# A change to a kernel

A Trainium2 kernel in raw Bass. Each change is traced through the code before it is run; then its result is given, and at the end why.

## The inputs

From the reference program:

~~~python
D_MODEL = 1024
BATCH = 1
SEQ = 256
DEPTH = 2
MEM_LEN = 256
XA_HEADS = 4
XA_HEAD_DIM = D_MODEL // XA_HEADS
D_FF = 256 * ((8 * D_MODEL // 3 + 255) // 256)
BRANCH_W = D_MODEL // 2
S5_GROUP = 16
S5_GROUPS = BRANCH_W // S5_GROUP
S5_STATE = 64
LRU_HEADS = 8
LRU_HEAD_DIM = BRANCH_W // LRU_HEADS
LRU_CONV = 4
LRU_C = 8.0
RW_HEAD_DIM = 64
RW_HEADS = BRANCH_W // RW_HEAD_DIM
RW_DECAY_RANK = 64
RW_A_RANK = 64
RW_GATE_RANK = 128
RW_COLS = 3 * BRANCH_W + RW_DECAY_RANK + RW_A_RANK + RW_GATE_RANK
N_BRANCH = 3
IN_COLS = BRANCH_W + 2 * BRANCH_W + RW_COLS + N_BRANCH * D_MODEL
IN_SPLITS = [BRANCH_W, 2 * BRANCH_W, 3 * BRANCH_W, 3 * BRANCH_W + RW_COLS]
RW_SPLITS = [BRANCH_W, 2 * BRANCH_W, 3 * BRANCH_W, 3 * BRANCH_W + RW_DECAY_RANK,
             3 * BRANCH_W + RW_DECAY_RANK + RW_A_RANK]
ALPHA = (2 * DEPTH) ** 0.25
BETA = (8 * DEPTH) ** -0.25
LN_EPS = 1e-5
RW_GN_EPS = 64e-5
kernel_name = "hybrid_s5_rglru_rwkv7_deepnorm_trunk"
~~~

The reference program's inputs, by name, type and shape:

~~~text
x: float32 [1, 256, 1024]
mem: float32 [1, 256, 1024]
ffn1_wg: float32 [2, 1024, 2816]
ffn1_wu: float32 [2, 1024, 2816]
ffn1_wd: float32 [2, 2816, 1024]
ln1_g: float32 [2, 1024]
ln1_b: float32 [2, 1024]
w_in: float32 [2, 1024, 6400]
s5_lam_re: float32 [2, 32, 64]
s5_lam_im: float32 [2, 32, 64]
s5_log_dt: float32 [2, 32]
s5_b_re: float32 [2, 32, 64, 16]
s5_b_im: float32 [2, 32, 64, 16]
s5_c_re: float32 [2, 32, 16, 64]
s5_c_im: float32 [2, 32, 16, 64]
s5_d: float32 [2, 512]
s5_glu_w1: float32 [2, 512, 1024]
s5_glu_w2: float32 [2, 512, 1024]
lru_conv_w: float32 [2, 4, 512]
lru_conv_b: float32 [2, 512]
lru_wa: float32 [2, 8, 64, 64]
lru_ba: float32 [2, 512]
lru_wx: float32 [2, 8, 64, 64]
lru_bx: float32 [2, 512]
lru_lambda: float32 [2, 512]
lru_w_out: float32 [2, 512, 1024]
rw_mu: float32 [2, 1792]
rw_w0: float32 [2, 512]
rw_w_up: float32 [2, 64, 512]
rw_a0: float32 [2, 512]
rw_a_up: float32 [2, 64, 512]
rw_g_up: float32 [2, 128, 512]
rw_k_k: float32 [2, 512]
rw_k_a: float32 [2, 512]
rw_r_k: float32 [2, 8, 64]
rw_ln_g: float32 [2, 512]
rw_ln_b: float32 [2, 512]
rw_w_out: float32 [2, 512, 1024]
mix_w_out: float32 [2, 1024, 1024]
ln2_g: float32 [2, 1024]
ln2_b: float32 [2, 1024]
xa_wq: float32 [2, 1024, 1024]
xa_wkv: float32 [2, 1024, 2048]
xa_wo: float32 [2, 1024, 1024]
ln3_g: float32 [2, 1024]
ln3_b: float32 [2, 1024]
ffn2_wg: float32 [2, 1024, 2816]
ffn2_wu: float32 [2, 1024, 2816]
ffn2_wd: float32 [2, 2816, 1024]
ln4_g: float32 [2, 1024]
ln4_b: float32 [2, 1024]
~~~

## The kernel

This version passes the check below. Parts that the changes do not touch are left out, as marked.

~~~python
from contextlib import ExitStack
import concourse.bass as bass
import numpy as np
from concourse import mybir
ALU = mybir.AluOpType
ACT = mybir.ActivationFunctionType
AX = mybir.AxisListType
F32 = mybir.dt.float32
F32R = mybir.dt.float32r
P = 128
D = 1024
T = 256
M = 256
# ... lines 14 to 17 left out
ND = D // P
# ... lines 19 to 33 left out
SPLIT = 3
# ... lines 35 to 46 left out
ROWS_B = [(f"ln{n}_{x}", ND) for n in range(4) for x in "gb"]
# ... lines 48 to 51 left out
    at, where = start, {}
# ... lines 53 to 82 left out
def ffn_items(i):
    out = []
    for j in range(NF // 2):
        out += [(f"g{i}", j), (f"u{i}", j)]
        if i == 0 and j == 8:
            out.append(("cT", 0))
        if i == 0 and j == 1:
            out.append(("rowsT", 0))
        if j >= 1:
            out.append((f"d{i}", j - 1))
    return out + [(f"d{i}", NF // 2 - 1)]
def plan():
    zs = [("z", j) for j in (0, 1, 6, 7, 8, 9, 10, 11, 12, 2, 3, 4, 5)]
    mid = [("gate", j) for j in range(4)] + [("w1", 0), ("w2", 0), ("w1", 1), ("w2", 1)]
    mid += [("gate", j) for j in range(4, 8)] + [("lru", 0), ("lru", 1)] + [("gate", j) for j in range(8, 12)]
    mid += [("memT", 0)] + [("k", j) for j in range(4)] + [("v", 0), ("rw", 0), ("rw", 1), ("v", 1)]
    mid += [("mix", j) for j in range(4)] + [("v", 2), ("v", 3)]
    zs = [zs[0], ("k0", 0)] + zs[1:6] + [("s5o", 0)] + zs[6:8] + [("s5o", 1)] + zs[8:10] + [("s5o", 2)] + zs[10:] + [("s5o", 3)]
    out = ffn_items(0) + [("bT", 0)] + zs + mid + [("q", j) for j in range(4)] + [("attn", h) for h in range(XH)]
    return out + [("wo", j) for j in range(4)] + ffn_items(1)
BANKS_OF = {"rowsT": 1, "memT": 4, "cT": 2, "bT": 4, "k0": 1, "s5o": 1, "g0": 2, "u0": 2, "g1": 2, "u1": 2, "z": 1, "gate": 1, "w1": 2, "w2": 2,
            "lru": 2, "rw": 2, "k": 1, "v": 1, "q": 1, "attn": 1}
# ... lines 105 to 110 stand in the diff
SQUARE = ("w1", "w2", "lru", "rw")
POOL_LO = [(_kind, 0, _m) for _kind in ("g0", "g1", "z") for _m in range(2)]
SPLIT_AT = {}
LO_AT = {}
for _n, _x in enumerate(PIECES * L):
    if _x[:2] not in PLAIN:
        _who = "pool" if _x in POOL_LO and _n != 1 else "dve"
# ... lines 118 to 124 stand in the diff
    with ExitStack() as ctx:
        cursor = [(nc.sbuf_base + 63) // 32 * 32]
        def sb(name, n, dtype=F32):
            t = nc.alloc_sbuf_tensor_at(name, [P, n], dtype, offset=cursor[0])
            cursor[0] += 4 * n
            return t, cursor[0] - 4 * n
        def rounded(name, place, at, *dims):
            n = 1
            for d in dims:
                n *= d
            return view(nc.alloc_sbuf_tensor_at(name, [P, n], F32R, offset=place + 4 * at), 0, *dims)
        per_layer, layer = {}, [0]
        def sem(name, n=None):
            s = nc.alloc_semaphore(name)
            per_layer[s.name] = n
            return s
        def at(s, n):
            return s, layer[0] * per_layer[s.name] + n
# ... lines 143 to 146 left out
        xT_t, _ = sb("xT", 2 * ND * T, F32R)
        reg_a, a_at = sb("region_a", 6144)
        reg_r, r_at = sb("region_r", 8192)
# ... lines 150 to 156 left out
        bT, _ = sb("s5_b", 2 * NW * P)
        cT, _ = sb("s5_c", 2 * NW * P)
        def view(region, at, *dims):
            n = 1
            for d in dims:
                n *= d
            v = region[:, at:at + n]
            if len(dims) == 1:
                return v
            names = "abcd"[:len(dims)]
            return v.rearrange(f"p ({' '.join(names)}) -> p {' '.join(names)}",
                               **{x: d for x, d in zip(names[1:], dims[1:])})
# ... lines 169 to 179 left out
        xtok = view(xtok_t, 0, NT, D)
        xT = [view(xT_t, i * ND * T, ND, T) for i in range(2)]
        xT_both = view(xT_t, 0, 2, ND, T)
        hT = [rounded("hT_hi", a_at, 0, 2 * HELD, T), rounded("hT_lo", w_at, 6144, 2 * HELD, T)]
        gates = view(reg_a, 0, ND, T)
        merged = view(reg_a, 2048, ND, T)
        BK = view(reg_a, 4096, NW, NC, 2, C)
        attn_p = view(reg_a, 0, XH, NT, M)
        attn_pT = view(reg_a, 2048, XH, 2, T)
        oT = [rounded("oT_hi", a_at, 4096, ND, T), rounded("oT_lo", w_at, 8192, ND, T)]
        cosT = view(reg_r, 0, NS, H)
        sinT = view(reg_r, 2048, NS, H)
        bT1 = reg_r[:, 4096:5120]
        cT1 = reg_r[:, 5120:6144]
        cN = [view(reg_r, 6144 + 512 * i, NW, P) for i in range(2)]
        k0T = view(reg_r, 7168, NW, 32)
        G = view(reg_r, 0, NQ * 2, P)
# ... lines 197 to 202 stand in the diff
        zu2 = view(reg_z, 0, NW, H, 2)
        zrw = view(reg_z, 1024, RWT, T + 1)
        V_AT = 1024 + 8 * (T + 1)
        LX_AT = 1024 + RWT * (T + 1)
        lx = view(reg_z, LX_AT, NW, T + 3)
        LY_AT = (LX_AT + NW * (T + 3) + 7) // 8 * 8
        ly = view(reg_z, LY_AT, NW, T)
        ly_r = [rounded("lru_y_hi", z_at, (LX_AT + 7) // 8 * 8, NW, T), rounded("lru_y_lo", z_at, LY_AT, NW, T)]
        memtok = view(reg_z, LX_AT, 2, D)
        b_raw = [view(reg_z, 256 * i, NS, 16) for i in range(2)]
        c_raw = [view(reg_z, 512 + 256 * i, NW, C) for i in range(2)]
        b_bd = [view(reg_a, 2048 + 512 * i, NW, P) for i in range(4)]
        c_bd = [view(reg_z, 2048 + 512 * i, NW, P) for i in range(2)]
        rot = [view(reg_z, 3072 + 1024 * i, NS // 2, H) for i in range(3)]
        prow = view(reg_z, 6144, 2, P)
        zu_r = [rounded("zu_hi", z_at, 2048, NW, T), rounded("zu_lo", z_at, 1024, NW, T)]
# ... lines 219 to 233 left out
        M_ = X_ = view(work, 5120, NQ, C)
        Usb = view(reg_a, 5120, NW, C)
        S0 = [view(reg_a, 5376 + 256 * i, NW, C) for i in range(2)]
        lnbc, lnbc0 = view(work, 0, 2, D), view(work, 6144, 2, D)
        sil = [view(work, 4096 + 512 * i, 512) for i in range(2)]
        htmp = [view(work, 5120 + 512 * i, 512) for i in range(2)]
        bt_tmp = [view(work, 8192 + 256 * i, NS, 16) for i in range(2)]
        c_tmp = [view(work, 8704 + 512 * i, NS, 32) for i in range(2)]
        xf = view(work, 6144, ND, T)
        qT = view(work, 4096, ND, T)
        yrw_r = [rounded("rwkv_y_hi", w_at, 6144, NW, T), rounded("rwkv_y_lo", w_at, 4096, NW, T)]
        merged_r = [rounded("merged_hi", w_at, 5120, ND, T), rounded("merged_lo", w_at, 7168, ND, T)]
        s5m = view(work, 0, 2, 2, 2, H)
        s5w = view(work, 1024, 2, 2, H)
        s5z = view(work, 1536, 2, 2, H)
        s5n = [[view(work, (2048, 6144)[i] + 1024 * b, 2, 2, 2, H) for b in range(2)] for i in range(2)]
# ... lines 250 to 255 stand in the diff
        def small_cols(name, n):
            col[name] = small[:, used[0]:used[0] + n]
            used[0] += n
            return col[name]
        stats = [small_cols(f"stats{t}", 12) for t in range(NT)]
        mv = [small_cols(f"mv{t}", 2) for t in range(NT)]
        vare = [small_cols(f"vare{t}", 1) for t in range(NT)]
        nbias = [small_cols(f"nbias{t}", 1) for t in range(NT)]
        rstd = [small_cols(f"rstd{t}", 1) for t in range(NT)]
        dt_, xr, rho, th, em, den = (small_cols(n, NS) for n in ("dt", "xr", "rho", "th", "em", "den"))
        ang, rnd, phi, s1, c1, aab = (small_cols(n, NS) for n in ("ang", "rnd", "phi", "s1", "c1", "aab"))
        nre, nim, fr, fi, t1, t2 = (small_cols(n, NS) for n in ("nre", "nim", "fr", "fi", "t1", "t2"))
        lbr, rho2, fr1, fi1 = (small_cols(n, NS) for n in ("lbr", "rho2", "fr1", "fi1"))
        dt_raw = small_cols("dt_raw", 2)
        u_, w_, w2_, pl = (small_cols(n, NW) for n in ("u", "w", "w2", "pl"))
# ... lines 271 to 279 left out
        def bank(b, *dims):
            names = "abcd"[:len(dims)]
            if len(dims) <= 1:
                return banks[b][:, :]
            return banks[b][:, :].rearrange(f"p ({' '.join(names)}) -> p {' '.join(names)}",
                                            **{x: d for x, d in zip(names[1:], dims[1:])})
        def rota(kind, j, b=0):
            return ROTA_AT[((kind, j), b)] % 4
# ... lines 288 to 298 left out
        s_piece = sem("piece_multiplied", len(PIECES))
# ... lines 300 to 391 left out
        s_Va = sem("rwkv_V_evac_act", 5)
        s_Vd = sem("rwkv_V_evac_dve", 5)
        s_U = sem("rwkv_U", 4)
        s_Ue = sem("rwkv_U_evac", 8)
        s_Sa = sem("rwkv_Sa", 4)
        s_Sae = sem("rwkv_Sa_evac", 4)
        s_Sn = sem("rwkv_state_product", 3)
        s_S = sem("rwkv_state", 3)
        s_y = sem("rwkv_y", 4)
        s_ye = sem("rwkv_y_evac", 8)
        s_mean = sem("rwkv_mean", 1)
        s_yc = sem("rwkv_centred", 1)
        s_ysq = sem("rwkv_centred_squared", 1)
        s_var = sem("rwkv_variance", 1)
        s_gnr = sem("rwkv_std", 1)
        s_yrw = sem("rwkv_gated", 1)
        s_yrwh = sem("rwkv_gated_hi", 1)
        s_yrwl = sem("rwkv_gated_lo", 1)
        s_gact = sem("gates_activated", 12)
        s_glu = sem("glu_sigmoid", 4)
        s_m = sem("merged_banks_read", 12)
        s_acc = sem("token_banks_multiplied", 12)
# ... lines 414 to 420 stand in the diff
        s_sc = sem("scores", 4)
        s_mx = sem("score_max", 4)
        s_ex2 = sem("softmax_exp", 4)
        s_pn = sem("softmax_normalised", 4)
        s_pT = sem("p_turned", 4)
        s_pTe = sem("p_turned_evac", 4)
        s_o = sem("o_product", 4)
        s_oe = sem("o_evac", 4)
        c_act, c_dve, c_pool = sem("act_chain"), sem("dve_chain"), sem("pool_chain")
        def sum_count(kind, j, m):
            return 4 * (int(kind[1]) * (NF // 2) + j) + (2 if kind[0] == "u" else 0) + m + 1
        def released(item, b):
            kind, j = item
            if kind in WIDE:
                return s_sum, sum_count(kind, j, b)
            if kind == "rowsT":
                return s_pcol, 1
            if kind == "cT":
                return s_bce, b + 1
            if kind == "bT":
                return s_bce, 2 + b + 1
            if kind == "k0":
                return s_bce, 7
            if kind == "s5o":
                return s_y5d, j + 1
            if kind == "memT":
                return s_memTl, b + 1
            if kind == "z":
                return s_z, ZORD.index(j) + 1
            if kind == "gate":
                return s_gact, j + 1
            if kind == "w2":
                return s_glu, 2 * j + b + 1
            if kind == "w1":
                return s_m, 2 * j + b + 1
            if kind == "lru":
                return s_m, 4 + 2 * j + b + 1
# ... lines 458 to 466 stand in the diff
                return s_oe, j + 1
            raise KeyError(kind)
        def source(l, kind, j, m):
            def rows(w, k0, nk, c0, n):
                part = w[l, bass.ds(k0 * P, nk * P), bass.ds(c0, n)]
                return part.rearrange("(k p) n -> p k n", p=P), nk, n
            if kind in SQUARE:
                w = {"w1": "s5_glu_w1", "w2": "s5_glu_w2", "lru": "lru_w_out", "rw": "rw_w_out"}[kind]
                return rows(io[w], 0, NW, 512 * j + 256 * m, 256)
            if kind in ("d0", "d1", "mix", "wo"):
                w = {"d0": "ffn1_wd", "d1": "ffn2_wd", "mix": "mix_w_out", "wo": "xa_wo"}[kind]
                return rows(io[w], j * 2 + m, 1, 0, D)
            if kind == "v":
                return rows(io["xa_wkv"], ND // 2 * m, ND // 2, D + 256 * j, 256)
            w, c0 = {"g0": ("ffn1_wg", 0), "u0": ("ffn1_wu", 0), "g1": ("ffn2_wg", 0), "u1": ("ffn2_wu", 0),
                     "z": ("w_in", 0), "gate": ("w_in", GATE0), "k": ("xa_wkv", 0),
                     "q": ("xa_wq", 0)}[kind]
            return rows(io[w], 0, ND, j * 256 + (c0 + P * m), P)
        def slot(ring, i, nk, cols):
            return ring[:, i * PIECE:i * PIECE + nk * cols].rearrange("p (k n) -> p k n", k=nk)
        def number(kind, j, m, l=None):
            return (layer[0] if l is None else l) * len(PIECES) + INDEX[(kind, j, m)]
# ... lines 489 to 496 left out
        def split_index(kind, j, m=1, ahead=0, l=None, further=True):
# ... lines 498 to 504 left out
        def done_chunk(eng, kind, j):
            eng.wait_ge(*at(s_piece, INDEX[(kind, j, 1)] + 1))
        class Steps:
            def __init__(self, eng, chain):
                self.eng, self.chain, self.n = eng, chain, {}
            def mark(self, ins, s):
                ins.then_inc(s, 1)
                self.n[s.name] = self.n.get(s.name, 0) + 1
                return self.n[s.name]
# ... lines 514 to 516 left out
        def parameter_rows(l):
# ... lines 518 to 522 left out
            for name, (r0, n) in PCOL_A.items():
# ... lines 524 to 530 left out
                elif name == "conv_w":
# ... lines 532 to 558 left out
        def _(sp):
# ... lines 560 to 562 left out
            def piece(l, n):
                kind, j, m = PIECES[n]
                n += l * len(PIECES)
                if n >= RAW:
                    sp.wait_ge(s_piece, n - RAW + 1)
# ... lines 568 to 592 left out
        def _(pe):
            mm = nc.tensor.matmul
            def claim(kind, j, b=0):
                r = ROTA_AT[((kind, j), b)]
                if r >= 4:
                    pe.wait_ge(*at(*released(*ROTA[r - 4])))
                elif layer[0]:
                    s, v = released(*max((x for x in ROTA if ROTA_AT[x] % 4 == r), key=ROTA_AT.get))
# ... lines 601 to 608 left out
            def mm3(o, a, b, first, last, **kw):
                mm(o, a[0], b[0], start=first, stop=False, **kw)
                mm(o, a[0], b[1], start=False, stop=False, **kw)
                return mm(o, a[1], b[0], start=False, stop=last, **kw)
            def half_chunk(kind, j, m, src, ready=None):
                if (kind, j) in PLAIN:
                    n = number(kind, j, m)
                    loaded(pe, n)
                    w, o = slot(raw, n % RAW, NW, 256), claim(kind, j, m)
                    for c in range(2):
                        for k in range(NW):
                            last = mm(o[:, c * T:(c + 1) * T], w[:, k, c * P:(c + 1) * P], src[:, k, :],
                                      start=(k == 0), stop=(k == NW - 1))
                elif kind in SQUARE:
                    o, w = claim(kind, j, m), take(kind, j, m)
                    for c in range(2):
# ... lines 625 to 637 stand in the diff
                                  skip_group_check=True)
                else:
                    if m == 0:
                        claim(kind, j)
                    o = banks[rota(kind, j)]
                    w = take(kind, j, m)
                    for i, k in enumerate(range(ND) if kind == "k" else (4, 5, 0, 1, 6, 7, 2, 3)):
                        if ready is not None and i % 2 == 0:
                            ready(k // 2)
                        last = mm3(o[:, m * T:(m + 1) * T], [x[:, k, :] for x in w], [x[:, k, :] for x in src],
                                   i == 0, i == ND - 1)
                last.then_inc(s_piece, 1)
            def first_chunk(kind, j, n):
                order, wide = (4, 5, 6, 7, 0, 1, 2, 3), kind in WIDE
                arriving = (4, 5, 0, 6, 1, 7, 2, 3)
                ws, os = [], []
                for m in range(2):
                    if wide or m == 0:
                        o = claim(kind, j, m)
                    os.append((o[:, 0:T], o[:, T:2 * T]) if wide else (o[:, m * T:(m + 1) * T],) * 2)
                    ws.append(take(kind, j, m))
                    for i, k in enumerate(arriving):
# ... lines 660 to 664 left out
                        for w in ws[m]:
                            mm(os[m][0], w[:, k, :], xT[0][:, k, :], start=((wide or m == 0) and i == 0 and w is ws[m][0]),
                               stop=(wide and i == ND - 1 and w is ws[m][1]), skip_group_check=True)
                for m in range(2):
                    for i, k in enumerate(order):
                        if m == 0 and i % 2 == 0:
                            pe.wait_ge(*at(s_xTd, 4 * n + i // 2 + 1))
                        last = mm(os[m][1], ws[m][0][:, k, :], xT[1][:, k, :], start=False,
                                  stop=(i == ND - 1), skip_group_check=True)
                    last.then_inc(s_piece, 1)
            def program_start(kind, j):
                order = (4, 5, 6, 7, 0, 1, 2, 3)
                pieces = [number(kind, j, m) for m in range(2)]
                his = [slot(ring_hi, SPLIT_AT[n] % SPLIT, ND, P) for n in pieces]
                os = [claim(kind, j, m) for m in range(2)]
                for m in range(2):
                    pe.wait_ge(s_hi, SPLIT_AT[pieces[m]] + 1)
                    for i, k in enumerate(order):
                        if m == 0 and i % 2 == 0:
                            pe.wait_ge(s_preA if k < 4 else s_preD, k // 2 % 2 + 1)
                        mm(os[m][:, 0:T], his[m][:, k, :], xT[0][:, k, :], start=(i == 0), stop=False,
                           skip_group_check=True)
                for m in range(2):
                    for i, k in enumerate(order):
                        if m == 0 and i % 2 == 0:
                            pe.wait_ge(s_preX, i // 2 + 1)
                        mm(os[m][:, T:2 * T], his[m][:, k, :], xT[1][:, k, :], start=False, stop=(i == ND - 1),
                           skip_group_check=True)
                for m in range(2):
                    lo = take(kind, j, m)[1]
                    for i, k in enumerate(order):
                        last = mm(os[m][:, 0:T], lo[:, k, :], xT[0][:, k, :], start=False, stop=(i == ND - 1),
                                  skip_group_check=True)
                    last.then_inc(s_piece, 1)
# ... lines 699 to 701 left out
            def token_piece(kind, j, m, src, first):
# ... lines 703 to 707 left out
                last.then_inc(s_piece, 1)
# ... lines 709 to 713 left out
            def token_last(kind, j, src):
                ws = [take(kind, j, m) for m in range(2)]
                for t in range(NT):
                    for h in range(2):
                        for m, w in enumerate(ws):
                            last = mm3(banks[4 + 2 * t + h][:, :], [x[:, held(kind, j) + m, t * P:(t + 1) * P] for x in src],
                                       [x[:, 0, 512 * h:512 * (h + 1)] for x in w], False, m == 1)
                            if t == 1 and h == 1:
                                last.then_inc(s_piece, 1)
                            elif m == 1:
                                last.then_inc(s_acc, 1)
            def ffn(i):
                for kind, j in ffn_items(i):
                    if kind[0] in "gu":
                        if kind == "g0" and j == 0 and layer[0] == 0:
                            program_start(kind, j)
                        elif kind[0] == "g" and j == 0:
# ... lines 731 to 733 left out
                    elif kind == "cT":
                        turn_bc("cT", (0, 1))
                    elif kind == "rowsT":
# ... lines 737 to 751 left out
            def last_bank():
                item = max((x for x in ROTA if ROTA_AT[x] % 4 == 0), key=ROTA_AT.get)
                pe.wait_ge(*at(*released(*item)))
                return banks[0]
            def ln_turn(n, between=None, idle=None):
# ... lines 757 to 763 left out
                for d in range(ND):
# ... lines 765 to 778 left out
            def turn_bc(kind, bs):
                for b in bs:
                    o, src = claim(kind, 0, b), (c_bd if kind == "cT" else b_bd)[b]
                    pe.wait_ge(*at(s_p3, b + 1 + (2 if kind == "bT" else 0)))
# ... lines 783 to 785 left out
            def s5_k0():
                o = claim("k0", 0)
                for t in range(NW):
                    for i in range(2):
                        for q in range(4):
                            c = slice(32 * q, 32 * q + 32)
                            last = mm(o[c, 32 * t:32 * t + 32], b_bd[i][:, t, c], view(cT, 512 * i, NW, P)[:, t, c],
                                      start=(t == 0 and i == 0), stop=(i == 1), skip_group_check=True)
# ... lines 794 to 807 left out
            for l in range(L):
                layer[0] = l
                ffn(0)
                turn_bc("bT", (0, 1))
                ln_turn(0, lambda: turn_bc("bT", (2, 3)))
# ... lines 813 to 818 left out
                def s5_in(t):
# ... lines 820 to 827 left out
                    for i in range(2):
                        for j, w in enumerate((bT1, bT)):
# ... lines 830 to 835 left out
                def s5_out(t):
# ... lines 837 to 841 left out
                    def term(j, at_k, n, w, c, i, stop=False):
                        for q in range(4):
                            r = slice(32 * q, 32 * q + 32)
                            last = mm(o[r, j, at_k:at_k + n], w[:, t, r], s5n[t % 2][q % 2][:, c, q // 2, i, 0:n],
                                      start=False, stop=stop, skip_group_check=True)
                        return last
                    for q in range(4):
                        r = slice(32 * q, 32 * q + 32)
                        mm(o[r, 0, :], k0T[r, t, :], zu2[r, t, :, 0], start=True, stop=False, skip_group_check=True)
                    for j in range(2):
                        at_k, n = (1, H - 1) if j == 0 else (0, H)
                        cr, ci = (view((cT1, cT)[j], 512 * i, NW, P) for i in range(2))
# ... lines 854 to 1045 left out
                for c in range(NC):
                    for h in range(8):
# ... lines 1048 to 1050 left out
                        last = mm(banks[4 + par][r, t * C:(t + 1) * C], G[:, 2 * q + par, 0:C], SV[:, c, h, :],
                                  start=(t == 0), stop=(c == 0), skip_group_check=True)
                    if c >= 1:
                        pe.wait_ge(*at(s_S, c))
                        for h in range(8):
                            t, par = h // 2, h % 2
                            r = slice(C * par, C * par + C)
                            last = mm(banks[4 + par][r, t * C:(t + 1) * C], AR[r, t, c, 0, :], S0[c % 2][r, t, :],
                                      start=False, stop=True, skip_group_check=True)
# ... lines 1060 to 1079 left out
                    for h in range(8):
# ... lines 1081 to 1084 left out
                        last = mm(o, SV[:, c, h, :], G[:, 2 * q + par, C:P], start=(t == 0), stop=(c == 0),
                                  skip_group_check=True)
                    if c >= 1:
                        for h in range(8):
                            t, par = h // 2, h % 2
                            r = slice(C * par, C * par + C)
                            last = mm(banks[5 - par][r, 256 + t * C:256 + (t + 1) * C], S0[c % 2][r, t, :],
                                      AR[r, t, c, 1, :], start=False, stop=True, skip_group_check=True)
                    last.then_inc(s_y, 1)
                pe.wait_ge(*at(s_memld, 16))
                os = [claim("memT", 0, b) for b in range(4)]
                for b in range(4):
                    for d in (2 * b, 2 * b + 1):
                        for t in range(2):
                            last = nc.tensor.transpose(os[b][:, (d % 2) * M + t * P:(d % 2) * M + (t + 1) * P],
# ... lines 1100 to 1105 left out
                def memory_values(j):
                    o = claim("v", j)
                    for m in range(2):
                        w = take("v", j, m)
                        for t in range(2):
                            for k in range(ND // 2):
                                last = mm3(o[:, t * 256:(t + 1) * 256],
                                           [x[:, ND // 2 * m + k, t * P:(t + 1) * P] for x in memT],
                                           [x[:, k, :] for x in w], m == 0 and t == 0 and k == 0,
                                           m == 1 and k == ND // 2 - 1, skip_group_check=True)
                        last.then_inc(s_piece, 1)
                def first_keys():
                    o, n = claim("k", 0)[:, 0:M], number("k", 0, 0)
                    pe.wait_ge(s_hi, SPLIT_AT[n] + 1)
                    hi = slot(ring_hi, SPLIT_AT[n] % SPLIT, ND, P)
                    for k in range(ND):
                        if k % 2 == 0:
                            pe.wait_ge(*at(s_memTe, k // 2 + 1))
                        mm(o, hi[:, k, :], memT[0][:, k, :], start=(k == 0), stop=False)
                    lo = take("k", 0, 0)[1]
                    for k in range(ND):
                        mm(o, lo[:, k, :], memT[0][:, k, :], start=False, stop=False)
                    for k in range(ND):
                        if k % 2 == 0:
                            pe.wait_ge(*at(s_memTl, k // 2 + 1))
                        last = mm(o, hi[:, k, :], memT[1][:, k, :], start=False, stop=(k == ND - 1))
                    last.then_inc(s_piece, 1)
                first_keys()
                half_chunk("k", 0, 1, memT)
                pe.wait_ge(*at(s_ysq, 1))
                for h in range(2):
                    last = mm(banks[6 + h][:, :], const("heads"), wk[1][:, 2 * h:2 * h + 2, :], start=True, stop=True)
                last.then_inc(s_var, 1)
                for j in range(1, 4):
                    by_channel("k", j, memT)
                memory_values(0)
                pe.wait_ge(*at(s_yrwl, 1))
                by_channel("rw", 0, yrw_r)
                by_channel("rw", 1, yrw_r)
                memory_values(1)
                pe.wait_ge(*at(s_gnr, 1))
                for j in range(4):
                    pe.wait_ge(*at(s_ml, j + 1))
                    by_token("mix", j, merged_r, j == 0, j == 3)
                memory_values(2)
                ln_turn(1)
                memory_values(3)
# ... lines 1153 to 1159 stand in the diff
                            last = mm(o[:, t * M:(t + 1) * M], qT[:, 2 * h + d, t * P:(t + 1) * P],
                                      kmT[:, 2 * h + d, :], start=(d == 0), stop=(d == 1))
                    last.then_inc(s_sc, 1)
                def turn_p(h):
                    pe.wait_ge(*at(s_pn, h + 1))
                    for t in range(NT):
                        for m in range(2):
                            last = nc.tensor.transpose(banks[rota("attn", h)][:, m * T + t * P:m * T + (t + 1) * P],
                                                       attn_p[:, h, t, m * P:(m + 1) * P], ident)
                    last.then_inc(s_pT, 1)
                def values(h):
                    pe.wait_ge(*at(s_pTe, h + 1))
                    for d in range(2):
                        for m in range(2):
                            last = mm(banks[rota("attn", h)][:, d * T:(d + 1) * T], vm[:, m, (2 * h + d) * P:(2 * h + d + 1) * P],
                                      attn_pT[:, h, m, :], start=(m == 0), stop=(m == 1))
# ... lines 1176 to 1208 left out
        def _(act):
            st = Steps(act, c_act)
            def f(o, i, func, **kw):
                return nc.scalar.activation(o, i, func, **kw)
            hi_at = [0]
            def hi_to(kind, j, m=1, ahead=0, l=None, further=True):
                while hi_at[0] <= split_index(kind, j, m, ahead, l, further):
                    i = hi_at[0]
                    if i >= SPLIT:
                        act.wait_ge(s_piece, SPLITS[i - SPLIT] + 1)
                    loaded(act, SPLITS[i])
                    st.mark(f(hi_flat(i), raw_flat(SPLITS[i]), ACT.Copy), s_hi)
                    hi_at[0] += 1
            def normalise(n, t):
                if t == 1:
# ... lines 1224 to 1226 left out
                    st.mark(f(x, x, ACT.Copy, scale=rstd[1]), s_lnxa)
# ... lines 1228 to 1250 left out
            def hidden_hi(i, j):
# ... lines 1252 to 1256 left out
                st.mark(f(hT[0][:, at_j:at_j + 2, :].rearrange("p a t -> p (a t)"), htmp[j % 2], ACT.Copy), s_hh)
# ... lines 1258 to 1271 left out
            f(table_col, reg_r[:, 7296:7297], ACT.Copy)
            send(8)
            for b in range(2):
                act.wait_ge(s_preT, 3 + b)
                f(xT[0][:, 2 * b:2 * b + 2, :], bank(4 + b, 2, T), ACT.Copy).then_inc(s_preA, 1)
# ... lines 1277 to 1279 left out
            for l in range(L):
# ... lines 1281 to 1294 left out
                def prep_evac(kind, bs):
                    for b in bs:
                        o = banks[rota(kind, 0, b)][:, :]
                        act.wait_ge(*at(s_bcT, b + 1 + (2 if kind == "bT" else 0)))
                        if kind == "bT":
                            ins = f(view(bT if b < 2 else bT1, 512 * (b % 2), 512), o, ACT.Copy)
                        else:
                            ins = f(view(cT, 512 * b, 512), o, ACT.Copy, scale=-1.0 if b else 1.0)
                            if b == 0:
                                ins = f(cN[0].rearrange("p t c -> p (t c)"), o, ACT.Copy, scale=-1.0)
                        st.mark(ins, s_bce)
                steps = {2: [prep1], 4: [prep2, prep3], 5: [lambda: rotation(0, "u0", 5, 0)],
                         8: [lambda: rotation(1, "u0", 8, 0)], 9: [lambda: prep_evac("cT", (0, 1))]}
                for j in range(NF // 2):
                    if j in steps:
                        hi_to("g0", j)
                    for g in steps.get(j, ()):
                        g()
                    silu(0, j)
                    hidden_hi(0, j)
                def ln_weights(n):
                    if n == 1:
                        act.wait_ge(*at(s_yrw, 1))
                    if n == 2:
                        act.wait_ge(*at(s_xg, 4))
                    if n == 3:
                        act.wait_ge(*at(s_xgd, 8))
                    for k, x in enumerate("gb"):
                        act.dma_start((lnbc if n else lnbc0)[:, k, :], io[f"ln{n + 1}_{x}"][l].unsqueeze(0).to_broadcast([P, D]))\
                            .then_inc(s_lnw, 16)
                hi_to("z", ZORD[0], 0, further=False)
                normalise(0, 0)
                prep_evac("bT", (0, 1))
                hi_to("z", ZORD[0], further=False)
                normalise(0, 1)
                ln(0, ("z", ZORD[1], 0))
                prep_evac("bT", (2, 3))
                dst = {0: zu[:, 0:2, :], 1: zu[:, 2:4, :], 2: lx[:, 0:2, 3:], 3: lx[:, 2:4, 3:],
                       4: ly[:, 0:2, :], 5: ly[:, 2:4, :]}
                dst.update({6 + k: zrw[:, 2 * k:2 * k + 2, 1:] for k in range(7)})
                act.wait_ge(*at(s_bce, 6))
                act.wait_ge(*at(s_rot, 8))
                for j in ZORD:
                    hi_to("z", j, ahead=1)
                    done_chunk(act, "z", j)
                    func = ACT.Gelu_apprx_tanh if j in (4, 5) else ACT.Copy
                    st.mark(f(dst[j], bank(rota("z", j), 2, T), func), s_z)
                    if j == ZORD[10]:
                        act.wait_ge(*at(s_shift, 2))
                        st.mark(f(lora_in[:, 1, :], zrw[:, 13, 1:], ACT.Sigmoid), s_lora_in)
                        st.mark(f(lora_in[0:C, 0, :], zrw[0:C, 12, 1:], ACT.Tanh), s_lora_in)
                    if j == ZORD[0]:
                        act.wait_ge(*at(s_k0, 1))
                        st.mark(f(k0T.rearrange("p t c -> p (t c)"), banks[rota("k0", 0)][:, 0:P], ACT.Copy), s_bce)
# ... lines 1349 to 1356 left out
                def gate_evac(j):
# ... lines 1358 to 1360 left out
                    st.mark(f(gates[:, 2 * (j % 4):2 * (j % 4) + 2, :], bank(rota("gate", j), 2, T), ACT.Sigmoid),
# ... lines 1362 to 1366 left out
                for t in range(NW):
                    st.mark(f(rk[:, t, :], rk[:, t, :], ACT.Copy, scale=pc("r_k", t)), s_rks)
# ... lines 1369 to 1373 left out
                for h in range(2):
                    st.mark(f(gRW[:, 2 * h:2 * h + 2, :], bank(6 + h, 2, T), ACT.Copy), s_lora_a)
# ... lines 1376 to 1384 left out
                st.mark(f(zu_r[0], zu, ACT.Copy), s_zuh)
                gate_evac(3)
                hi_to("w2", 0, further=False)
                def glu_sigmoid(j, between):
                    for b in range(2):
                        if b:
                            hi_to(*between, further=False)
                        act.wait_ge(*at(s_piece, INDEX[("w2", j, b)] + 1))
                        if j:
                            act.wait_ge(*at(s_m, b + 1))
                        st.mark(f(glu[:, 2 * b:2 * b + 2, :], bank(rota("w2", j, b), 2, T), ACT.Sigmoid), s_glu)
                act.wait_ge(*at(s_tok, 1))
                for b in range(2):
                    st.mark(f(BKtok[:, 4 * b:4 * b + 4, :], bank(4 + b, 4, P), ACT.Copy), s_toke)
                hi_to("w1", 1, 0, further=False)
                act.wait_ge(*at(s_tok, 2))
                for b in range(2):
                    st.mark(f(SV[C:P, :, 2 * b:2 * b + 2, :], bank(4 + b, 4, 2, C)[C:P], ACT.Copy), s_toke)
# ... lines 1403 to 1423 left out
                for i in range(5):
                    hi_to(*fill[i])
                    if i == 4:
                        act.wait_ge(*at(s_V, 9))
                        st.mark(f(X_[:, 1::2, :], bank(7, 8, C), ACT.Copy), s_Va)
                        break
                    act.wait_ge(*at(s_W, 2 * i + 1))
                    st.mark(f(W_[:, 1::2, :], bank(7, 8, C), ACT.Copy), s_Wa)
                    act.wait_ge(*at(s_V, 2 * i + 2))
                    st.mark(f(V_[:, 1], bank(5, 8, C), ACT.Copy), s_Va)
                    if i == 2:
                        act.wait_ge(*at(s_yl, NW))
                        st.mark(f(ly_r[0], ly, ACT.Copy), s_ylh)
# ... lines 1437 to 1440 left out
                for c in range(NC):
                    hi_to("gate", 8 + c)
                    act.wait_ge(*at(s_Sa, c + 1))
                    for par in range(2):
                        ins = f(SV[0:C, c, par::2, :], bank(6 + par, 2, NW, C)[0:C, 1], ACT.Copy)
                    st.mark(ins, s_Sae)
                    hi_to("gate", 8 + c, ahead=1)
                    gate_evac(8 + c)
                    if c == 0:
                        done_chunk(act, "lru", 1)
                        act.dma_start(memtok, io["mem"][0].rearrange("(t p) d -> p t d", p=P)).then_inc(s_memld, 16)
                    act.wait_ge(*at(s_y, c + 1))
                    for par in range(2):
                        r = slice(C * par, C * par + C)
                        st.mark(f(yT[r, :, C * c:C * c + C], bank(5 - par, 2, NW, C)[r, 1], ACT.Copy), s_ye)
                for b in range(4):
                    if b == 1:
                        hi_to("k", 0)
                    act.wait_ge(*at(s_memT, b + 1))
                    st.mark(f(memT[0][:, 2 * b:2 * b + 2, :], bank(rota("memT", 0, b), 2, M), ACT.Copy), s_memTe)
# ... lines 1461 to 1466 stand in the diff
                def merged_hi(j):
                    act.wait_ge(*at(s_m, 8 + j + 1))
                    st.mark(f(merged_r[0][:, 2 * j:2 * j + 2, :], merged[:, 2 * j:2 * j + 2, :], ACT.Copy), s_mh)
                act.wait_ge(*at(s_yc, 1))
                st.mark(f(wk[1], wk[0], ACT.Square), s_ysq)
                hi_to("k", 1)
                act.wait_ge(*at(s_var, 1))
                for h in range(2):
                    ins = f(wk[2][:, 2 * h:2 * h + 2, :], bank(6 + h, 2, T), ACT.Sqrt, bias=GNE, scale=1.0 / C)
                st.mark(ins, s_gnr)
# ... lines 1477 to 1483 stand in the diff
                hi_to("rw", 0, further=False)
                v_evac(0)
                ln_weights(1)
                hi_to("rw", 1)
                hi_to("v", 1, 0)
                merged_hi(0)
                merged_hi(1)
                hi_to("v", 1)
                merged_hi(2)
                merged_hi(3)
                hi_to("mix", 0)
                v_evac(1)
                hi_to("v", 2, 0, further=False)
                hi_to("v", 2, 1, further=False)
                hi_to("v", 3, 0, further=False)
                normalise(1, 0)
# ... lines 1500 to 1507 left out
                def softmax_exp(h):
                    act.wait_ge(*at(s_mx, h + 1))
                    for t in range(NT):
                        k = NT * h + t
                        ins = f(attn_p[:, h, t, :], banks[rota("attn", h)][:, t * M:(t + 1) * M], ACT.Exp, bias=nmax[:, k:k + 1],
                                scale=1.0 / 16.0, accum_out=rsum[:, k:k + 1])
                    st.mark(ins, s_ex2)
                def q_evac(j):
                    done_chunk(act, "q", j)
                    st.mark(f(qT[:, 2 * j:2 * j + 2, :], bank(rota("q", j), 2, T), ACT.Copy), s_q)
                def p_evac(h):
                    act.wait_ge(*at(s_pT, h + 1))
                    st.mark(f(attn_pT[:, h, :, :], bank(rota("attn", h), 2, T), ACT.Copy), s_pTe)
                def o_hi(h):
                    act.wait_ge(*at(s_o, h + 1))
                    st.mark(f(oT[0][:, 2 * h:2 * h + 2, :], bank(rota("attn", h), 2, T), ACT.Copy), s_oh)
# ... lines 1524 to 1569 left out
        def _(dve):
# ... lines 1571 to 1636 left out
            def add_halves(kind, j, m, o):
                dve.wait_ge(*at(s_piece, INDEX[(kind, j, m)] + 1))
                x = banks[rota(kind, j, m)]
# ... lines 1640 to 1688 left out
            def prep():
                dve.wait_ge(*at(s_rowsT, 1))
                o = banks[rota("rowsT", 0)]
# ... lines 1692 to 1840 left out
            for l in range(L):
# ... lines 1842 to 1870 left out
                def s5_skip(t):
                    dve.wait_ge(*at(s_y5, t + 1))
                    u = zu2[:, t].rearrange("p k j -> p j k")
                    y = banks[rota("s5o", t)][:, 0:T].rearrange("p (j k) -> p j k", j=2)
# ... lines 1875 to 1966 left out
                def merge(k):
# ... lines 1968 to 1970 left out
                    if k < 4:
# ... lines 1972 to 1974 left out
                        st.then(tt(tmp, tmp, bank(rota("w1", j, b), 2, T), ALU.mult))
# ... lines 1976 to 1980 left out
                    st.then(tt(tmp, gates[:, sl, :], bank(rota(kind, j, b), 2, T), ALU.mult))
# ... lines 1982 to 2093 left out
                def mem_lo(b):
                    dve.wait_ge(*at(s_memTe, b + 1))
                    sl = slice(2 * b, 2 * b + 2)
                    st.mark(tt(memT[1][:, sl, :], bank(rota("memT", 0, b), 2, M), memT[0][:, sl, :], ALU.subtract),
# ... lines 2098 to 2145 left out
                def score_max(h):
                    dve.wait_ge(*at(s_sc, h + 1))
                    k = slice(NT * h, NT * h + NT)
                    st.then(v.tensor_reduce(nmax[:, k], bank(rota("attn", h), NT, M), AX.X, ALU.max))
# ... lines 2150 to 2158 left out
                def o_evac(h):
# ... lines 2160 to 2162 left out
                    st.mark(tt(oT[1][:, sl, :], bank(rota("attn", h), 2, T), oT[0][:, sl, :], ALU.subtract), s_oe)
# ... lines 2164 to 2199 left out
        def _(pool):
# ... lines 2201 to 2232 left out
            def hidden_lo(i, j):
                pool.wait_ge(*at(s_hh, i * (NF // 2) + j + 1))
                at_j = held("d", j)
                hi, lo = (x[:, at_j:at_j + 2, :].rearrange("p a t -> p (a t)") for x in hT)
                st.mark(tt(lo, htmp[j % 2], hi, ALU.subtract), s_hl)
            piece_lo("g0", 0, 0, 0)
            for l in range(L):
# ... lines 2240 to 2267 left out
                    hidden_lo(0, 6 + i)
                pool.wait_ge(*at(s_bce, 2))
                lr, li = (x.unsqueeze(2).to_broadcast([P, NS, 32]) for x in (lbr, nim))
                cr, ci = (view(cT, 512 * i, NS, 32) for i in range(2))
                o_re, o_im = (cT1[:, 512 * i:512 * i + 512].rearrange("p (s c) -> p s c", s=NS) for i in range(2))
                o_neg = cN[1].rearrange("p t (q c) -> p (t q) c", q=4)
                tt(c_tmp[0], cr, lr, ALU.mult)
                st.then(tt(c_tmp[1], ci, li, ALU.mult))
                st.then(tt(o_re, c_tmp[0], c_tmp[1], ALU.add))
                st.then(g.tensor_scalar(o_neg, o_re, -1.0, None, ALU.mult), s_c1)
                tt(c_tmp[0], ci, lr, ALU.mult)
                st.then(tt(c_tmp[1], cr, li, ALU.mult))
                st.then(tt(o_im, c_tmp[0], c_tmp[1], ALU.subtract), s_c1)
                hidden_lo(0, 10)
                ln(0, ("z", ZORD[0], l))
                pool.wait_ge(*at(s_bce, 6))
                pool.wait_ge(*at(s_rot, 8))
                st.then(g.memset(zrw[:, :, 0:1], 0.0), s_zz)
# ... lines 2286 to 2291 stand in the diff
                    hidden_lo(1, j)
                ln(3, ("g0", 0, l + 1) if l + 1 < L else None)
N_PAR_DMA = len(ROWS_A) + len(ROWS_B)
_INS = ['x', 'mem', 'ffn1_wg', 'ffn1_wu', 'ffn1_wd', 'ln1_g', 'ln1_b', 'w_in', 's5_lam_re', 's5_lam_im', 's5_log_dt',
        's5_b_re', 's5_b_im', 's5_c_re', 's5_c_im', 's5_d', 's5_glu_w1', 's5_glu_w2', 'lru_conv_w', 'lru_conv_b',
        'lru_wa', 'lru_ba', 'lru_wx', 'lru_bx', 'lru_lambda', 'lru_w_out', 'rw_mu', 'rw_w0', 'rw_w_up', 'rw_a0',
        'rw_a_up', 'rw_g_up', 'rw_k_k', 'rw_k_a', 'rw_r_k', 'rw_ln_g', 'rw_ln_b', 'rw_w_out', 'mix_w_out', 'ln2_g',
        'ln2_b', 'xa_wq', 'xa_wkv', 'xa_wo', 'ln3_g', 'ln3_b', 'ffn2_wg', 'ffn2_wu', 'ffn2_wd', 'ln4_g', 'ln4_b']
def kernel(**inputs):
    import concourse.bacc as _bacc
    from concourse.bass_utils import run_bass_kernel_spmd as _run
    nc = _bacc.Bacc("TRN2", target_bir_lowering=False, num_devices=1)
    arrays, io = {}, {}
    for name in _INS:
        a = np.ascontiguousarray(inputs[name])
        arrays[f"in_{name}_dram"] = a
# ... lines 2308 to 2315 left out
~~~

## The check

Each version is built for the chip and then run in the instruction-level simulator with its race detector on. The run must end, and the outputs must be finite and agree with the reference within bounds. A version can fail by a data race, a semaphore race, a deadlock, NaN or inf, wrong values, a read of memory that it has not written, or a refusal by the build. The simulator fills memory that was never written with NaN and refuses most reads of bytes that still belong to an earlier tile.

## Change 1, to the kernel above

~~~diff
--- before.py
+++ after.py
@@ -105,6 +105,10 @@
 NOT_WEIGHTS = ("attn", "rowsT", "cT", "bT", "k0", "s5o", "memT")
 PLAN = plan()
 WIDE = ("g0", "u0", "g1", "u1")
+def wide(kind, j):
+    return kind in WIDE or kind == "k" and j != 0
+def banks_of(kind, j):
+    return 2 if wide(kind, j) else BANKS_OF.get(kind, 0)
 PIECES = [(kind, j, m) for kind, j in PLAN if kind not in NOT_WEIGHTS for m in range(2)]
 INDEX = {x: n for n, x in enumerate(PIECES)}
 PLAIN = (("w1", 0),)
@@ -118,7 +122,7 @@
         SPLIT_AT[_n] = len(SPLIT_AT)
         LO_AT[_n] = (_who, sum(w == _who for w, _ in LO_AT.values()))
 SPLITS = list(SPLIT_AT)
-ROTA = [(x, b) for x in PLAN for b in range(BANKS_OF.get(x[0], 0))]
+ROTA = [(x, b) for x in PLAN for b in range(banks_of(*x))]
 ROTA_AT = {x: n for n, x in enumerate(ROTA)}
 ZORD = [x[1] for x in PLAN if x[0] == "z"]
 def trunk(nc, io, consts, out):
@@ -197,6 +201,7 @@
         BKtok = view(reg_r, 4096, NQ, P)
         SV = view(reg_r, 6144, NC, 8, C)
         memT = [rounded("memT_hi", r_at, 0, ND, M), rounded("memT_lo", r_at, 2048, ND, M)]
+        memT_both = rounded("memT_both", r_at, 0, 2, ND, M)
         kmT = view(reg_r, 4096, ND, M)
         vm = view(reg_r, 6144, 2, D)
         zu = view(reg_z, 0, NW, T)
@@ -250,6 +255,7 @@
         kk = view(work, 3072, NW, T)
         kk_sq = view(work, 0, NW, T)
         glu = view(work, 9216, NW, T)
+        key_halves = [view(r, 512 * i, 2, M) for r in (bT, cT) for i in range(2)]
         mtmp = view(reg_a, 4096, NW, T)
         col = {}
         used = [0]
@@ -414,7 +420,9 @@
         s_bonr = sem("rwkv_bonus_read", 1)
         s_dtx = sem("log_dt_rows_spread", 1)
         s_zz = sem("row_zeros_written", 2)
-        s_kv = sem("memory_kv_evac", 8)
+        s_kv = sem("memory_kv_evac", 5)
+        s_khalf = sem("memory_key_halves_copied", 6)
+        s_ksum = sem("memory_key_halves_added", 6)
         s_memT = sem("memory_turned", 4)
         s_memTe = sem("memory_turned_evac", 4)
         s_q = sem("q_evac", 4)
@@ -458,9 +466,9 @@
             if kind == "rw":
                 return s_m, 8 + 2 * j + b + 1
             if kind == "k":
-                return s_kv, j + 1
+                return (s_khalf, 2 * j + b - 1) if j else (s_kv, 1)
             if kind == "v":
-                return s_kv, 4 + j + 1
+                return s_kv, 1 + j + 1
             if kind == "q":
                 return s_q, j + 1
             if kind == "attn":
@@ -625,13 +633,13 @@
                         for k in range(NW):
                             last = mm3(o[:, c * T:(c + 1) * T], [x[:, k, c * P:(c + 1) * P] for x in w],
                                        [x[:, k, :] for x in src], k == 0, k == NW - 1)
-                elif kind in WIDE:
+                elif wide(kind, j):
                     n, o = number(kind, j, m), claim(kind, j, m)
                     pe.wait_ge(s_hi, SPLIT_AT[n] + 1)
                     hi = slot(ring_hi, SPLIT_AT[n] % SPLIT, ND, P)
                     both = o[:, :].rearrange("p (a t) -> p a t", a=2)
                     for k in range(ND):
-                        mm(both, hi[:, k, :], xT_both[:, :, k, :], start=(k == 0), stop=(k == ND - 1), skip_group_check=True)
+                        mm(both, hi[:, k, :], (memT_both if kind == "k" else xT_both)[:, :, k, :], start=(k == 0), stop=(k == ND - 1), skip_group_check=True)
                     lo = take(kind, j, m)[1]
                     for k in range(ND):
                         last = mm(o[:, 0:T], lo[:, k, :], src[0][:, k, :], start=False, stop=(k == ND - 1),
@@ -1153,7 +1161,8 @@
                 def scores(h):
                     pe.wait_ge(*at(s_q, h + 1))
                     if h == 0:
-                        pe.wait_ge(*at(s_kv, 8))
+                        pe.wait_ge(*at(s_kv, 5))
+                        pe.wait_ge(*at(s_ksum, 6))
                     o = claim("attn", h)
                     for t in range(NT):
                         for d in range(2):
@@ -1461,6 +1470,12 @@
                 def k_evac(j):
                     done_chunk(act, "k", j)
                     st.mark(f(kmT[:, 2 * j:2 * j + 2, :], bank(rota("k", j), 2, M), ACT.Copy), s_kv)
+                def k_half(j, m):
+                    n = 2 * j + m - 2
+                    if n >= 4:
+                        act.wait_ge(*at(s_ksum, n - 3))
+                    act.wait_ge(*at(s_piece, INDEX[("k", j, m)] + 1))
+                    st.mark(f(key_halves[n % 4], bank(rota("k", j, m), 2, M), ACT.Copy), s_khalf)
                 def v_evac(j):
                     done_chunk(act, "v", j)
                     st.mark(f(vm[:, :, 256 * j:256 * j + 256], bank(rota("v", j), 2, 256), ACT.Copy), s_kv)
@@ -1477,7 +1492,8 @@
                 k_evac(0)
                 for j in range(1, 4):
                     hi_to("k", j, ahead=1)
-                    k_evac(j)
+                    k_half(j, 0)
+                    k_half(j, 1)
                 hi_to("v", 0)
                 act.wait_ge(*at(s_yrw, 1))
                 st.mark(f(yrw_r[0], wk[0], ACT.Copy), s_yrwh)
@@ -2286,6 +2302,12 @@
                 st.then(g.memset(lx[:, :, 0:3], 0.0), s_zz)
                 pool.wait_ge(*at(s_nrm, 1))
                 st.then(tt(kkn, kkn, NEG_HALF.to_broadcast([P, 2 * NT * NW]), ALU.pow), s_nrr)
+                for j in range(1, 4):
+                    for m in range(2):
+                        n = 2 * j + m - 2
+                        pool.wait_ge(*at(s_khalf, n + 1))
+                        x = key_halves[n % 4]
+                        st.mark(tt(kmT[:, 2 * j + m, :], x[:, 0, :], x[:, 1, :], ALU.add), s_ksum)
                 ln(1)
                 ln(2, ("g1", 0, l))
                 for j in range(NF // 2):
~~~

### Trace

1. Hunks in order.
 - `wide`/`banks_of`: `k` with j = 1..3 takes two rotating banks each.
 - `ROTA` is built from `banks_of(*x)`.
 - `memT_both`: an F32R tensor at `r_at`, [2, ND, M].
 - `key_halves`: four 512-column views of `bT` and `cT`.
 - Semaphores: `s_kv` goes from 8 to 5 per layer; `s_khalf` 6 and `s_ksum` 6 are new.
 - `released`: new counts for `k` and `v`.
 - `half_chunk`: `k` 1..3 takes the wide branch with a 512-column moving operand.
 - `scores`: waits `s_kv` 5 and `s_ksum` 6.
 - ACT: `k_half` replaces `k_evac` for j = 1..3.
 - Pool: six adds into `kmT` before `ln(1)`.

2. Does `memT_both` name the right bytes? `memT_hi` starts at column 0 and holds 8*256 = 2048 columns; `memT_lo` starts at 2048. `memT_both[:, 0]` covers 0..2047 and `[:, 1]` covers 2048..4095. The bytes are written as `memT_hi` by ACT and as `memT_lo` by DVE, both F32R. `memT_both` itself has no writer under its own name, unlike `xT_both`, which is a view of `xT_t`. The bytes are written, so the simulator finds no NaN there. Before `k` 1, `first_keys` waits `s_memTe` up to 4 and `s_memTl` up to 4 on the same PE stream, so both halves have landed. No printed line shows a builder check by name; this stays a small residue.

3. Is the new matmul legal and arithmetically equal? The output is `both`, 2*256 = 512 fp32 columns, exactly one 2 KiB bank. The Trainium skill's PSUM page allows 512 columns in one bank and says the first-matmul flag clears bits over that bank in the written quadrants. With k = 0, `start=True` covers the whole bank. Later hi terms accumulate on both halves, and the lo terms add to `o[:, 0:T]` with `start=False`. Half 0 holds hi*hi + lo*hi; half 1 holds hi*lo. Their sum is the same three terms as `mm3`. `T` and `M` are both 256. m = 0 and m = 1 use different banks, so neither start flag clears the other's bits.

4. Does `wide` resolve properly? `first_chunk` binds a local `wide`, but only inside that function. `half_chunk` sees the module function. `half_chunk("k", 0, 1, memT)` gives False for j = 0 and keeps the old branch, continuing the bank claimed by `first_keys`. The body of `by_channel` is left out.

5. Rotation, with r the index of `memT` bank 0. k0 is r+4; k1 r+5, r+6; k2 r+7, r+8; k3 r+9, r+10; v0 r+11; rw0 r+12, r+13; rw1 r+14, r+15; v1 r+16.
 - k1 waits `s_memTl` 2 and 3.
 - k2 waits `s_memTl` 4 and `s_kv` 1.
 - k3 waits `s_khalf` 1 and 2.
 - v0 waits `s_khalf` 3; rw0 waits 4 and 5; rw1 waits 6 and then `s_kv` 2.
 - v1 waits rw0's `s_m` 9.
 `released` gives 2j+b-1: (1,0) is 1, (1,1) is 2, (2,0) is 3, (3,1) is 6, matching the ACT order. v0 gives 2 and v3 gives 5, against `k_evac(0)` as 1 and four `v_evac`. Counts agree with 5 per layer.

6. Does the layer wrap still work? With NF/2 = 11 pairs, as the `ffn_items` and weight shapes give, the old list has 161 entries and the new has 164. The last four are `g1` 10 and `u1` 10, two banks each, at 160..163. Bank 0's last user becomes `g1` 10, b = 0, released by its own `s_sum` count. `last_bank` and `claim` both find it by `max`, so the shift moves with them. Nothing printed addresses banks 0..3 by number except through these.

7. Can the hi ring or the claims lock? ACT before `k_half(1,0)` runs `hi_to("k", 1, ahead=1)`. With SPLIT = 3 a hi slot waits for the piece three splits earlier. Taking the reach as one piece ahead: the split for `k` (2,0) needs `k` (0,1), already issued by PE. At j = 3 the split of `v` (0,0) needs `k` (2,1), whose bank claim needs only `s_kv` 1. `k_evac(0)` supplies that earlier on ACT. The exact line of `split_index` is left out, but its call arguments are unchanged. No cycle appears.

8. Reuse of `key_halves`. n = 0..5 for (1,0)..(3,1); slots 0,1,2,3,0,1. n = 4 waits `s_ksum` 1, the completed Pool read of slot 0; n = 5 waits 2, the read of slot 1. Pool add n waits `s_khalf` n+1 before reading. In the second layer the counts become 6+n+1 through `at`. Slots 2 and 3 are used once a layer.

9. Are `bT` and `cT` free by then? PE reads `bT` in `s5_in` and `cT` in `s5_out` and `s5_k0`, all earlier on PE than `k` 1. ACT waits `s_piece` for `k` (1,0), and the Trainium skill's TensorE page states that matmuls complete in program order, so those reads are finished. Pool's own reads of `cT` for `s_c1` precede its adds and feed the C matrices PE used. In the next layer ACT rewrites `cT` at `prep_evac("cT")`; the Pool reads are behind `s_ksum` 6, which PE waits in `scores`, and ACT later waits on scores through `s_mx`. The adds' reads are therefore ordered before the rewrite. Some s5 lines are left out, but both regions are plainly S5 weights.

10. Pool writing `kmT`: columns 4096..6143 of `reg_r` previously held `BKtok`, read by PE. `s_khalf` 1 follows ACT's piece wait, which follows those PE reads, and ACT's own `BKtok` writes lie earlier on ACT. The adds write `kmT[:, 2j+m]` for 2..7; `k_evac(0)` writes 0 and 1. Piece m holds channels `P*m`, so the index fits. `memT` at 0..4095 is untouched. Operands are SBUF only, so the Trainium skill's ban on GpSimd in PSUM is kept; ACT does the PSUM read.

11. Pool neighbours: before the adds it waits `s_nrm`, produced early in RWKV; after them comes `ln(1)`, whose gamma and beta are loaded by `ln_weights(1)` later than all `k_half` calls on ACT. Holding Pool for `s_khalf` 6 blocks nothing that `k` needs, since `POOL_LO` lists only g0, g1 and z pieces.

12. Does `scores` see all keys and values? `s_kv` 5 covers k0 and v0..v3; `s_ksum` 6 covers the Pool writes as completed increments. `s_kv` waits in omitted lines cannot be checked.

13. Weighing: every wait count, bank release and buffer reuse traced closes. The riskiest new access is ACT's overwrite of `key_halves` slots 0 and 1 at n = 4 and 5, closed by `act.wait_ge(*at(s_ksum, n - 3))`. The residue is the unwritten name `memT_both` and the omitted lines. The forecast is a pass.

Verdict before the run: it passes the check (chance of passing: 82 in 100).

### Result

The version read memory that it had not written, or went out of bounds.

~~~text
RuntimeError: Attempt to read data for sbuf tensor memT_both_71 (id: 28) accessed memory that's potentially conflicting with
  - memT_hi_69 (line 139, 
~~~

## Trying a fix

Step 2 flagged this as residue: `memT_both_71` is a third allocation, so the 512-column `mm` reads bytes still held by `memT_hi_69` (the cut message ends there) and, by code, `memT_lo`. Writers and reader need one tensor, as `xT_both` has; `key_halves` and `kmT` already view their own regions.

~~~diff
--- before.py
+++ after.py
@@ -201,6 +201,6 @@
         BKtok = view(reg_r, 4096, NQ, P)
         SV = view(reg_r, 6144, NC, 8, C)
-        memT = [rounded("memT_hi", r_at, 0, ND, M), rounded("memT_lo", r_at, 2048, ND, M)]
         memT_both = rounded("memT_both", r_at, 0, 2, ND, M)
+        memT = [memT_both[:, i] for i in range(2)]
         kmT = view(reg_r, 4096, ND, M)
         vm = view(reg_r, 6144, 2, D)
~~~

Every write through `memT[0]` or `memT[1]` now lands in the tensor that `memT_both` reads, at the same 2048-column offsets, so the ownership refusal should go. No space or count changes. The integer index must keep the `[P, ND, M]` shape, as `zu2[:, t]` does. The larger risk is a fault hidden behind the first stop: a left-out `s_kv` wait, or a race on `key_halves`. Chance of passing: 83 in 100.

The patched version passed the check.

The run confirms that one shared allocation ends the refusal, with every wait of change 1 in place; it was not on a chip. The patch only quiets the ownership check: addresses, values and order are the same as in the failing version. It gives up no overlap and no part of the change, and the printed lines show no other place to mend. The left-out `s_kv` wait that the forecast feared did not show.

## Why change 1 failed

The deciding rule is in the check's own statement, a refusal of bytes that "still belong to an earlier tile". Before the change PE read each half through the tensor that had written it, `memT[0]` or `memT[1]`, so writer and reader had one owner. On a chip (not run) this fault should do no harm: the same bytes hold the right F32R values, and `first_keys` waits for `s_memTe` and `s_memTl` to reach 4 on the same PE stream before the wide product.

The trace in hindsight. The forecast was wrong at step 2. It noted that `memT_both` "has no writer under its own name", then assumed that bytes written under another name satisfy the check, because they are not NaN. It looked for a builder check in the printed lines and called the rest "a small residue". The contrast it noticed was the evidence: `xT_both = view(xT_t, 0, 2, ND, T)` and `xT` are views of one allocation, while `rounded` calls `nc.alloc_sbuf_tensor_at` anew each time. The three allocations' ranges, 0..2047, 2048..4095 and 0..4095, show the overlap before any run. Step 13 then named the `key_halves` reuse as the riskiest access, although the wait there closes it. The patched version keeps that reuse, its waits and the new bank counts, and passes.

To carry over. When a change adds an SBUF allocation over bytes that another allocation holds, check that the bytes read through it were also written through it, or through a view of it; correct bytes and complete waits do not satisfy the simulator's ownership check.
